# Reordered start of the first MLP product, in-place operand mixing, and late row statistics for half the residual

A Trainium2 kernel in Tile, reviewed for correctness before it was run.

## The reference

~~~python
import jax, jax.numpy as jnp
from jax import lax
import numpy as np
D_MODEL = 2048
BATCH = 1
SEQ = 512
DEPTH = 1
CHUNK = 64
Q_BLOCK = 128
N_MIXERS = 3
RMS_EPS = 1e-6
SB_HEADS = 16
SB_HEAD_DIM = D_MODEL // SB_HEADS
HG_HEADS = 16
HG_KEY_DIM = D_MODEL // HG_HEADS
HG_VAL_DIM = D_MODEL // HG_HEADS
HG_WIDTH = HG_HEADS * HG_KEY_DIM
MLA_HEADS = 16
MLA_NOPE = 128
MLA_ROPE = 64
MLA_V = 128
MLA_Q_RANK = 768
MLA_KV_RANK = 512
ROPE_THETA = 10000.0
D_FF = 4 * D_MODEL
kernel_name = "hybrid_stickbreak_hgrn2_mla_stream"
def _n_layers_of(m):
    return len(range(m, DEPTH, N_MIXERS))
def rms_norm(x, g):
    xf = x.astype(jnp.float32)
    y = xf * lax.rsqrt(jnp.mean(xf * xf, axis=-1, keepdims=True) + RMS_EPS)
    return (y * g.astype(jnp.float32)).astype(x.dtype)
def _sweep_query_blocks(block_fn, queries):
    B, S = queries[0].shape[:2]
    nb = S // Q_BLOCK
    blocked = tuple(a.reshape(B, nb, Q_BLOCK, *a.shape[2:]).swapaxes(0, 1) for a in queries)
    starts = jnp.arange(nb, dtype=jnp.int32) * Q_BLOCK
    out = lax.map(lambda xs: block_fn(xs[0], *xs[1]), (starts, blocked))
    return out.swapaxes(0, 1).reshape(B, S, *out.shape[3:])
def stick_breaking_mixer(h, w_qkv, w_o):
    B, S, _ = h.shape
    qkv = h @ w_qkv
    q, k, v = [a.reshape(B, S, SB_HEADS, SB_HEAD_DIM) for a in jnp.split(qkv, 3, axis=-1)]
    key_idx = jnp.arange(S)
    scale = SB_HEAD_DIM ** -0.5
    def block(q0, qb):
        z = jnp.einsum('bqhd,bkhd->bhqk', qb, k).astype(jnp.float32) * scale
        t = q0 + jnp.arange(Q_BLOCK)
        mask = key_idx[None, :] < t[:, None]
        log_one_minus = jnp.where(mask, -jax.nn.softplus(z), 0.0)
        after = lax.cumsum(log_one_minus, axis=3, reverse=True) - log_one_minus
        A = jnp.where(mask, jnp.exp(jax.nn.log_sigmoid(z) + after), 0.0)
        return jnp.einsum('bhqk,bkhd->bqhd', A.astype(v.dtype), v)
    o = _sweep_query_blocks(block, (q,))
    return o.reshape(B, S, SB_HEADS * SB_HEAD_DIM) @ w_o
def hgrn2_mixer(h, w_in, g_norm, w_o, lb):
    B, S, _ = h.shape
    N = S // CHUNK
    proj = h @ w_in
    q, fz, i, g = jnp.split(proj, [HG_WIDTH, 2 * HG_WIDTH, 2 * HG_WIDTH + HG_HEADS * HG_VAL_DIM], axis=-1)
    fz = fz.astype(jnp.float32)
    log_f = jnp.logaddexp(jnp.log(lb), jnp.log1p(-lb) + jax.nn.log_sigmoid(fz))
    k = (1.0 - lb) * jax.nn.sigmoid(-fz)
    def to_chunks(a, d):
        return a.astype(jnp.float32).reshape(B, N, CHUNK, HG_HEADS, d).transpose(1, 0, 3, 2, 4)
    xs = (to_chunks(q, HG_KEY_DIM), to_chunks(k, HG_KEY_DIM),
          to_chunks(i, HG_VAL_DIM), to_chunks(log_f, HG_KEY_DIM))
    causal = jnp.tril(jnp.ones((CHUNK, CHUNK), dtype=bool))[None, None, :, :, None]
    def step(state, chunk):
        qc, kc, vc, lfc = chunk
        b = jnp.cumsum(lfc, axis=2)
        b_last = b[:, :, -1:, :]
        o_inter = jnp.einsum('bhtc,bhcv->bhtv', qc * jnp.exp(b), state)
        diff = jnp.where(causal, b[:, :, :, None, :] - b[:, :, None, :, :], -jnp.inf)
        scores = jnp.einsum('bhtc,bhsc,bhtsc->bhts', qc, kc, jnp.exp(diff))
        o_intra = jnp.einsum('bhts,bhsv->bhtv', scores, vc)
        new_state = (jnp.exp(b_last[:, :, 0, :])[..., None] * state
                     + jnp.einsum('bhsc,bhsv->bhcv', kc * jnp.exp(b_last - b), vc))
        return new_state, o_inter + o_intra
    state0 = jnp.zeros((B, HG_HEADS, HG_KEY_DIM, HG_VAL_DIM), jnp.float32)
    _, o = lax.scan(step, state0, xs)
    o = o.transpose(1, 0, 3, 2, 4).reshape(B, S, HG_HEADS, HG_VAL_DIM)
    o = o * lax.rsqrt(jnp.mean(o * o, axis=-1, keepdims=True) + RMS_EPS) * g_norm.astype(jnp.float32)
    o = o.reshape(B, S, HG_HEADS * HG_VAL_DIM) * jax.nn.silu(g.astype(jnp.float32))
    return o.astype(h.dtype) @ w_o
def _rope_cos_sin(positions):
    inv_freq = ROPE_THETA ** (-jnp.arange(0, MLA_ROPE, 2, dtype=jnp.float32) / MLA_ROPE)
    ang = positions.astype(jnp.float32)[..., None] * inv_freq
    return jnp.cos(ang), jnp.sin(ang)
def _apply_rope(x, cos, sin):
    x1, x2 = jnp.split(x.astype(jnp.float32), 2, axis=-1)
    return jnp.concatenate([x1 * cos - x2 * sin, x1 * sin + x2 * cos], axis=-1).astype(x.dtype)
def mla_mixer(h, positions, w_dkv, q_norm, kv_norm, w_uq, w_ukv, w_o):
    B, S, _ = h.shape
    c_q, c_kv, k_pe = jnp.split(h @ w_dkv, [MLA_Q_RANK, MLA_Q_RANK + MLA_KV_RANK], axis=-1)
    c_q = rms_norm(c_q, q_norm)
    c_kv = rms_norm(c_kv, kv_norm)
    q = (c_q @ w_uq).reshape(B, S, MLA_HEADS, MLA_NOPE + MLA_ROPE)
    q_nope, q_pe = q[..., :MLA_NOPE], q[..., MLA_NOPE:]
    kv = (c_kv @ w_ukv).reshape(B, S, MLA_HEADS, MLA_NOPE + MLA_V)
    k_nope, v = kv[..., :MLA_NOPE], kv[..., MLA_NOPE:]
    cos, sin = _rope_cos_sin(positions)
    q_pe = _apply_rope(q_pe, cos[:, :, None, :], sin[:, :, None, :])
    k_pe = _apply_rope(k_pe, cos, sin)
    key_chunk = jnp.arange(S) // CHUNK
    scale = (MLA_NOPE + MLA_ROPE) ** -0.5
    def block(q0, qn, qp):
        s = (jnp.einsum('bqhd,bkhd->bhqk', qn, k_nope)
             + jnp.einsum('bqhr,bkr->bhqk', qp, k_pe)).astype(jnp.float32) * scale
        q_chunk = (q0 + jnp.arange(Q_BLOCK)) // CHUNK
        mask = key_chunk[None, :] <= q_chunk[:, None]
        p = jax.nn.softmax(jnp.where(mask, s, -jnp.inf), axis=-1)
        return jnp.einsum('bhqk,bkhd->bqhd', p.astype(v.dtype), v)
    o = _sweep_query_blocks(block, (q_nope, q_pe))
    return o.reshape(B, S, MLA_HEADS * MLA_V) @ w_o
def sq_relu_mlp(h, w1, w2):
    return jnp.square(jax.nn.relu(h @ w1)) @ w2
def setup_inputs(seed: int = 0) -> dict:
    key = jax.random.key(seed)
    ks = jax.random.split(key, 20)
    n_sb, n_hg, n_mla = _n_layers_of(0), _n_layers_of(1), _n_layers_of(2)
    def w(k, shape, fan_in):
        return jax.random.normal(k, shape, jnp.float32) * (fan_in ** -0.5)
    def gain(k, shape):
        return 1.0 + 0.02 * jax.random.normal(k, shape, jnp.float32)
    return {
        "x": jax.random.normal(ks[0], (BATCH, SEQ, D_MODEL), jnp.float32),
        "positions": jnp.broadcast_to(jnp.arange(SEQ, dtype=jnp.int32), (BATCH, SEQ)),
        "norm_mix": gain(ks[1], (DEPTH, D_MODEL)),
        "norm_mlp": gain(ks[2], (DEPTH, D_MODEL)),
        "final_norm": gain(ks[3], (D_MODEL,)),
        "sb_w_qkv": w(ks[4], (n_sb, D_MODEL, 3 * SB_HEADS * SB_HEAD_DIM), D_MODEL),
        "sb_w_o": w(ks[5], (n_sb, SB_HEADS * SB_HEAD_DIM, D_MODEL), SB_HEADS * SB_HEAD_DIM),
        "hg_w_in": w(ks[6], (n_hg, D_MODEL, 3 * HG_WIDTH + HG_HEADS * HG_VAL_DIM), D_MODEL),
        "hg_lb_logits": 0.5 * jax.random.normal(ks[7], (DEPTH, HG_WIDTH), jnp.float32),
        "hg_g_norm": gain(ks[8], (n_hg, HG_VAL_DIM)),
        "hg_w_o": w(ks[9], (n_hg, HG_HEADS * HG_VAL_DIM, D_MODEL), HG_HEADS * HG_VAL_DIM),
        "mla_w_dkv": w(ks[10], (n_mla, D_MODEL, MLA_Q_RANK + MLA_KV_RANK + MLA_ROPE), D_MODEL),
        "mla_q_norm": gain(ks[11], (n_mla, MLA_Q_RANK)),
        "mla_kv_norm": gain(ks[12], (n_mla, MLA_KV_RANK)),
        "mla_w_uq": w(ks[13], (n_mla, MLA_Q_RANK, MLA_HEADS * (MLA_NOPE + MLA_ROPE)), MLA_Q_RANK),
        "mla_w_ukv": w(ks[14], (n_mla, MLA_KV_RANK, MLA_HEADS * (MLA_NOPE + MLA_V)), MLA_KV_RANK),
        "mla_w_o": w(ks[15], (n_mla, MLA_HEADS * MLA_V, D_MODEL), MLA_HEADS * MLA_V),
        "mlp_w1": w(ks[16], (DEPTH, D_MODEL, D_FF), D_MODEL),
        "mlp_w2": w(ks[17], (DEPTH, D_FF, D_MODEL), D_FF),
    }
def reference(x, positions, norm_mix, norm_mlp, final_norm, sb_w_qkv, sb_w_o, hg_w_in,
              hg_lb_logits, hg_g_norm, hg_w_o, mla_w_dkv, mla_q_norm, mla_kv_norm,
              mla_w_uq, mla_w_ukv, mla_w_o, mlp_w1, mlp_w2):
    p_lb = jax.nn.softmax(hg_lb_logits.astype(jnp.float32), axis=0)
    lb_all = jnp.cumsum(p_lb, axis=0) - p_lb[0]
    h = x
    for i in range(DEPTH):
        m, j = i % N_MIXERS, i // N_MIXERS
        a = rms_norm(h, norm_mix[i])
        if m == 0:
            y = stick_breaking_mixer(a, sb_w_qkv[j], sb_w_o[j])
        elif m == 1:
            y = hgrn2_mixer(a, hg_w_in[j], hg_g_norm[j], hg_w_o[j], lb_all[i])
        else:
            y = mla_mixer(a, positions, mla_w_dkv[j], mla_q_norm[j], mla_kv_norm[j],
                          mla_w_uq[j], mla_w_ukv[j], mla_w_o[j])
        h = h + y
        h = h + sq_relu_mlp(rms_norm(h, norm_mlp[i]), mlp_w1[i], mlp_w2[i])
    return rms_norm(h, final_norm)
_drawn_inputs = setup_inputs
def setup_inputs(seed=0):
    import zlib
    import numpy as np
    out = dict(_drawn_inputs(seed))
    spreads = {}
    factors = {'norm_mix': 3.896, 'norm_mlp': 3.344, 'final_norm': 2.939}
    for name, (base, spread) in spreads.items():
        noise = np.random.default_rng([zlib.crc32(name.encode()), seed]).standard_normal(out[name].shape)
        drawn = base * np.exp(spread * noise) if base else spread * noise
        out[name] = __import__('jax').numpy.asarray(drawn.astype(out[name].dtype))
    for name, factor in factors.items():
        out[name] = (out[name] * factor).astype(out[name].dtype)
    return out
~~~

## The kernel before

This version passed the check below.

~~~python
from contextlib import ExitStack
import concourse.bass as bass
import concourse.tile as tile
from concourse import mybir
from concourse._compat import with_exitstack
from concourse.masks import make_identity
F32 = mybir.dt.float32
F32R = mybir.dt.float32r
AF = mybir.ActivationFunctionType
ALU = mybir.AluOpType
PSUM = bass.MemoryType.PSUM
DRAM = bass.MemoryType.DRAM
P = 128
S = 512
D = 2048
DF = 8192
H = 16
NT = S // P
NK = D // P
W = 512
G = 2
EPS = 1e-6
NWARM = 10
class Panel:
    def __init__(self, srcs, nk, acts, weights_still, evac):
        self.srcs = srcs
        self.nk = nk
        self.acts = acts
        self.weights_still = weights_still
        self.evac = evac
@with_exitstack
def trunk_kernel(
    ctx: ExitStack,
    tc: tile.TileContext,
    x: bass.AP,
    x_t: bass.AP,
    g_mix: bass.AP,
    g_mlp: bass.AP,
    g_fin: bass.AP,
    w_qkv: bass.AP,
    w_o: bass.AP,
    w_1: bass.AP,
    w_2: bass.AP,
    out: bass.AP,
):
    nc = tc.nc
    const = ctx.enter_context(tc.tile_pool(name="const", bufs=1))
    tp = ctx.enter_context(tc.tile_pool(name="tp", bufs=60))
    wp = ctx.enter_context(tc.tile_pool(name="wp", bufs=6))
    rp = ctx.enter_context(tc.tile_pool(name="rp", bufs=2))
    acc_a = ctx.enter_context(tc.tile_pool(name="acc_a", bufs=4, space=PSUM))
    dram = ctx.enter_context(tc.tile_pool(name="dram", bufs=1, space=DRAM))
    h_dram = {(tb, n): dram.tile([P, W], F32, name=f"h_{tb}_{n}") for tb in range(NT) for n in range(4)}
    a_dram = {(name, u, i): dram.tile([P, 2, 256], F32, name=f"a{name}_{u}_{i}")
              for name in ("11", "12", "s1", "s4", "s2", "s3", "22") for u in range(DF // 512) for i in range(2)}
    homes = {"more": tp}
    def slot(dt=F32, name="t", pool=None):
        return (pool or tp).tile([P, W], dt, name=name, tag="t")
    def f(ap):
        return ap.bitcast(F32)
    gm = const.tile([P, NK], F32, name="gm")
    gl = const.tile([P, NK], F32, name="gl")
    nc.gpsimd.dma_start(gm, g_mix)
    ones = const.tile([P, P], F32, name="ones")
    nc.vector.memset(ones, 1.0)
    stat = const.tile([P, 64], F32, name="stat")
    nc.scalar.activation(stat[:, 0:1], ones[:, 0:1], AF.Square)
    ident = const.tile([P, P], F32, name="ident")
    make_identity(nc, ident)
    rstd = const.tile([P, NT], F32, name="rstd")
    qs, nqs = stat[:, 12:16], stat[:, 16:20]
    ss_h, ms_h, rho = stat[:, 20:36], stat[:, 36:40], stat[:, 40:44]
    cond, nrho = stat[:, 4:8], stat[:, 8:12]
    ss_f = stat[:, 44:64]
    fin = const.tile([P, 5 * NT], F32, name="fin")
    tmp = const.tile([P, 12], F32, name="tmp")
    def rsqrt(dst, v, t0, t1):
        nc.scalar.activation(t0, v, AF.Sqrt)
        nc.vector.reciprocal(t0, t0)
        nc.vector.tensor_tensor(out=t1, in0=t0, in1=t0, op=ALU.mult)
        nc.vector.tensor_tensor(out=t1, in0=t1, in1=v, op=ALU.mult)
        nc.vector.tensor_scalar(out=t1, in0=t1, scalar1=-0.5, scalar2=1.5, op0=ALU.mult, op1=ALU.add)
        nc.vector.tensor_tensor(out=dst, in0=t0, in1=t1, op=ALU.mult)
    panels, pieces = [], []
    state = {"dma": 0, "split": 0}
    raws, splits = {}, {}
    def add_panel(p):
        panels.append(p)
        p.first_piece = len(pieces)
        for g in range(p.nk // G):
            pieces.append((p, g))
    def halves(i):
        return [slice(j, j + 1) for j in range(G)] if i == 0 else [slice(0, G)]
    def load(n):
        while state["dma"] < min(n, len(pieces)):
            i = state["dma"]
            p, g = pieces[i]
            raw = rp.tile([P, G, W], F32, name="raw", tag="raw")
            at = 0
            for w, r0, c0, width in p.srcs:
                src = w[r0 + g * G * P : r0 + (g + 1) * G * P, c0 : c0 + width]
                src = src.rearrange("(j p) n -> p j n", p=P)
                for js in halves(i):
                    nc.sync.dma_start(raw[:, js, at : at + width], src[:, js, :])
                at += width
            raws[i] = raw
            state["dma"] += 1
    def split(n):
        while state["split"] < min(n, len(pieces)):
            i = state["split"]
            load(i + 1)
            raw = raws.pop(i)
            hi = wp.tile([P, G, W], F32R, name="whi", tag="w")
            lo = wp.tile([P, G, W], F32R, name="wlo", tag="w")
            for js in halves(i):
                nc.scalar.copy(hi[:, js, :], raw[:, js, :])
                nc.vector.tensor_tensor(
                    out=lo[:, js, :], in0=raw[:, js, :], in1=f(hi[:, js, :]), op=ALU.subtract)
            splits[i] = [(hi[:, j, :], lo[:, j, :]) for j in range(G)]
            state["split"] += 1
    def mm3(ps, a, b, start, stop, goes_on=False):
        nc.tensor.matmul(ps, lhsT=a[0], rhs=b[0], start=start, stop=False, skip_group_check=goes_on)
        nc.tensor.matmul(ps, lhsT=a[0], rhs=b[1], start=False, stop=False, skip_group_check=goes_on)
        nc.tensor.matmul(ps, lhsT=a[1], rhs=b[0], start=False, stop=stop, skip_group_check=goes_on)
    def ahead(i):
        split(i + 1)
        load(i + 4)
        split(i + 3)
    def run(p, pool, step=None, steps=1, behind=None):
        banks = [pool.tile([P, W], F32, name=f"acc{b}", tag="acc") for b in range(4)]
        ng = p.nk // G
        for g in range(ng):
            i = p.first_piece + g
            ahead(i)
            if behind and g == ng - 1:
                behind()
            parts = splits.pop(i)
            for b in range(4):
                if step is not None and b % (4 // steps) == 4 // steps - 1:
                    step()
                for j in range(G):
                    k = g * G + j
                    act = p.acts(k)
                    ca = slice(b * P, (b + 1) * P)
                    hi, lo = parts[j]
                    if p.weights_still:
                        a = (hi[:, ca], lo[:, ca])
                        m = act
                    else:
                        a = (act[0][:, ca], act[1][:, ca])
                        m = (hi, lo)
                    mm3(banks[b], a, m, k == 0, k == p.nk - 1)
                if g == ng - 1:
                    p.evac(b, banks[b])
    xT = {}
    o_in = [{} for _ in range(4)]
    qT, kT, vv = {}, {}, {}
    def evac_v(grp):
        def go(tb, ps):
            hi, lo = slot(F32R, "vhi"), slot(F32R, "vlo")
            nc.scalar.activation(hi, ps, AF.Copy, scale=rstd[:, tb : tb + 1])
            nc.vector.scalar_tensor_tensor(
                out=lo, in0=ps, scalar=rstd[:, tb : tb + 1], in1=f(hi), op0=ALU.mult, op1=ALU.subtract)
            vv[grp, tb] = (hi, lo)
        return go
    own = {}
    units = []
    behind = []
    def evac_qk(pair):
        def go(b, ps):
            h = 2 * pair + b % 2
            if b < 2:
                hi, lo = slot(F32R, "qhi"), slot(F32R, "qlo")
                nc.scalar.copy(hi, ps)
                nc.vector.tensor_tensor(out=lo, in0=ps, in1=f(hi), op=ALU.subtract)
                qT[h] = (hi, lo)
            else:
                t, hi, lo = slot(F32, "kt"), slot(F32R, "khi"), slot(F32R, "klo")
                nc.vector.tensor_tensor(out=t, in0=ps, in1=own["rstd_bc"], op=ALU.mult)
                nc.scalar.copy(hi, t)
                nc.vector.tensor_tensor(out=lo, in0=t, in1=f(hi), op=ALU.subtract)
                kT[h] = (hi, lo)
            if b == 3:
                units.extend((hh, qb) for hh in (2 * pair, 2 * pair + 1) for qb in range(NT))
        return go
    hn = {}
    mixes = {}
    half_in = {}
    mixed = {}
    def evac_o(c, q):
        def go(p, m, ps):
            th, nh, sign, last = SINK[p]
            tb, n = 2 * th + m, 2 * q + nh
            if (tb, n) not in hn:
                hn[tb, n] = slot(F32, "h")
                nc.scalar.copy(hn[tb, n], ps)
            else:
                t = hn[tb, n]
                nc.vector.tensor_tensor(out=t, in0=t, in1=ps, op=ALU.add if sign > 0 else ALU.subtract)
            t = hn[tb, n]
            if not last:
                return
            if c == 0:
                nc.gpsimd.dma_start(t, x[tb * P : (tb + 1) * P, n * W : (n + 1) * W], accum_op=ALU.add)
                return
            junk = slot(F32, "junk")
            nc.scalar.activation(junk, t, AF.Square, accum_out=ss_h[:, tb * 4 + n : tb * 4 + n + 1])
            nc.sync.dma_start(h_dram[tb, n], t)
            if m:
                if q:
                    half_ready(th, n)
                elif p == 6:
                    condition()
                    for nn in range(2):
                        for h in range(2):
                            half_ready(h, nn)
        return go
    def half_ready(th, n):
        pairs = (2 * n, 2 * n + 1)
        side.append(lambda: scale_h(th, n))
        for kp in pairs:
            side.append(lambda kp=kp: turn_h(th, kp))
        if th == 0:
            for kp in pairs:
                if kp < 4:
                    mixes[kp] = mix_h(kp)
                side.append(mixes[kp % 4][kp // 4])
        elif n < 2:
            side.extend(mixes[kp][5] for kp in pairs)
        else:
            rest = [[mixes[kp - 4][i] for kp in pairs] for i in (2, 3, 4, 6)]
            if n == 3:
                owed[:] = rest
            else:
                side.extend(t for mine, theirs in zip(rest, owed) for t in theirs + mine)
    owed = []
    def scaled_split(ps, g, k):
        hi, lo = slot(F32R, "thi"), slot(F32R, "tlo")
        nc.scalar.activation(hi, ps, AF.Copy, scale=g[:, k : k + 1])
        nc.vector.scalar_tensor_tensor(
            out=lo, in0=ps, scalar=g[:, k : k + 1], in1=f(hi), op0=ALU.mult, op1=ALU.subtract)
        return hi, lo
    def condition():
        v = tmp[:, 0:4]
        by_n = ss_h.rearrange("p (b n) -> p b n", n=4)
        nc.vector.tensor_tensor(out=v, in0=by_n[:, :, 0], in1=by_n[:, :, 1], op=ALU.add)
        nc.vector.tensor_scalar(out=v, in0=v, scalar1=2.0 / D, scalar2=EPS, op0=ALU.mult, op1=ALU.add)
        nc.scalar.activation(v, v, AF.Sqrt)
        nc.vector.reciprocal(cond, v)
    def token_scales():
        sums, t0 = tmp[:, 8:12], tmp[:, 4:8]
        nc.vector.tensor_reduce(
            out=sums, in_=ss_h.rearrange("p (b n) -> p b n", n=4), axis=mybir.AxisListType.X, op=ALU.add)
        nc.vector.tensor_scalar(out=ms_h, in0=sums, scalar1=1.0 / D, scalar2=EPS, op0=ALU.mult, op1=ALU.add)
        nc.vector.tensor_tensor(out=t0, in0=cond, in1=cond, op=ALU.mult)
        nc.vector.tensor_tensor(out=t0, in0=t0, in1=ms_h, op=ALU.mult)
        nc.vector.reciprocal(rho, t0)
        nc.vector.tensor_scalar(out=nrho, in0=rho, scalar1=-1.0, scalar2=None, op0=ALU.mult)
    hs = {}
    def scale_h(th, n):
        for tb in (2 * th, 2 * th + 1):
            hs[tb, n] = slot(F32, "hs")
            nc.scalar.activation(hs[tb, n], hn[tb, n], AF.Copy, scale=cond[:, tb : tb + 1])
    def turn_h(th, kp):
        n, jj = kp // 2, kp % 2
        tag = "at" if jj else "ot"
        if th == 0:
            tag = "z"
        ps = att_ps.tile([P, 2, 256], F32, name="ht", tag=tag, bufs=2 if tag == "z" else 1)
        for i in range(2):
            c = slice((2 * jj + i) * P, (2 * jj + i + 1) * P)
            for m in range(2):
                nc.tensor.transpose(out=ps[:, i, m * P : (m + 1) * P], in_=hs[2 * th + m, n][:, c], identity=ident)
        t = slot(F32, "hin").rearrange("p (i q) -> p i q", q=256)
        for i in range(2):
            nc.scalar.activation(t[:, i, :], ps[:, i, :], AF.Copy, scale=gl[:, 2 * kp + i : 2 * kp + i + 1])
        half_in[th, kp] = t
    def operand(name):
        pool = homes["more"] if name in ("22h", "22l") else tp
        return slot(F32R, name, pool).rearrange("p (i q) -> p i q", q=256)
    def mix_tasks(blocks, keep):
        got = {}
        def part(name, a):
            hi, lo = operand(name + "h"), operand(name + "l")
            nc.scalar.copy(hi, a)
            nc.vector.tensor_tensor(out=lo, in0=a, in1=f(hi), op=ALU.subtract)
            keep(name, hi, lo)
        def mix(name, a, b, op):
            got[name] = slot(F32, "mix").rearrange("p (i q) -> p i q", q=256)
            nc.vector.tensor_tensor(out=got[name], in0=a, in1=b, op=op)
        def s1():
            mix("s1", blocks(1, 0), blocks(1, 1), ALU.subtract)
            part("s1", got["s1"])
        def s4():
            mix("s2", got["s1"], blocks(0, 0), ALU.subtract)
            mix("s4", blocks(0, 1), got["s2"], ALU.add)
            part("s4", got["s4"])
        def s3():
            mix("s3", blocks(0, 0), blocks(1, 0), ALU.subtract)
            part("s3", got["s3"])
        return [lambda: part("11", blocks(0, 0)), lambda: part("12", blocks(0, 1)), s1, s4,
                lambda: part("s2", got["s2"]), s3, lambda: part("22", blocks(1, 1))]
    def mix_h(jp):
        def keep(name, hi, lo):
            mixed.setdefault(name, {})[jp] = (hi, lo)
        return mix_tasks(lambda th, kh: half_in[th, jp + 4 * kh], keep)
    def mix_a(u, done):
        def keep(name, *parts):
            for i, t in enumerate(parts):
                nc.sync.dma_start(a_dram[name, u, i], f(t))
        return mix_tasks(lambda th, kh: done[th, kh], keep)
    def mix_o(g):
        def keep(name, hi, lo):
            mixed.setdefault(name, {})["o", g] = (hi, lo)
        return mix_tasks(lambda th, kh: o_in[g][th, kh], keep)
    def load_a(c, names):
        for name in names:
            for pl in range(2):
                parts = (operand(name + "h"), operand(name + "l"))
                for i, t in enumerate(parts):
                    nc.sync.dma_start(f(t), a_dram[name, 2 * c + pl, i])
                mixed[name][c, pl] = parts
    ORDER = (
        ("11", "a", "x", (0, 1)),
        ("12", "c", "z", None),
        ("s1", "a", "y", "b"),
        ("s4", "b", "y", (0, 1)),
        ("s2", "a", "x", "c"),
        ("s3", "b", "x", None),
        ("22", "a", "x", None),
    )
    FIRST = {"a": (0, 0), "b": (1, 1), "c": (1, 0)}
    class Unit:
        def __init__(self, block, jn, width, evac):
            self.block, self.jn, self.width, self.evac = block, jn, width, evac
            self.raw, self.acc = {}, {}
        def fetch(self, chain):
            for pc in range(2):
                pool, tag = {"a": (homes["r"], "ra"), "b": (homes["r"], "rb"), "c": (rp, "raw")}[chain]
                t = pool.tile([P, self.jn, self.width], F32, name=tag, tag=tag,
                              bufs={"a": 4, "b": 2, "c": 2}[chain])
                nc.sync.dma_start(t, self.block(*FIRST[chain], pc))
                self.raw[chain, pc] = t
    units2 = []
    order = []
    ready = {}
    done = {"split": 0, "run": 0}
    def split2(upto):
        while done["split"] < min(upto, len(order)):
            i = done["split"]
            n, p = order[i]
            u, (_, chain, _, more) = units2[n], ORDER[p]
            parts = []
            for pc in range(2):
                raw = u.raw[chain, pc]
                hi = wp.tile([P, u.jn, u.width], F32R, name="whi", tag="w")
                lo = wp.tile([P, u.jn, u.width], F32R, name="wlo", tag="w")
                nc.scalar.copy(hi, raw)
                nc.vector.tensor_tensor(out=lo, in0=raw, in1=f(hi), op=ALU.subtract)
                parts.append((hi, lo))
                if more == "c" and n <= NO:
                    nc.gpsimd.dma_start(raw, u.block(*FIRST["c"], pc), accum_op=ALU.add)
                elif more in ("b", "c"):
                    nc.vector.tensor_tensor(out=raw, in0=raw, in1=u.raw[more, pc], op=ALU.add)
                elif more:
                    nc.gpsimd.dma_start(raw, u.block(*more, pc), accum_op=ALU.add)
            ready[i] = parts
            done["split"] += 1
            for number, chain, ahead_by in ((4, "c", 1), (5, "b", 1), (6, "a", 2)):
                if p == number and n + ahead_by < len(units2):
                    units2[n + ahead_by].fetch(chain)
    side = []
    def run2(count, pools, pace=1, step=None):
        for _ in range(count):
            i = done["run"]
            done["run"] += 1
            un, p = order[i]
            u, still = units2[un], NO <= un < END1
            n = 256 if still else W
            left, _, name, _ = ORDER[p]
            split2(i + 2)
            parts = ready.pop(i)
            fresh = (name, 0) not in u.acc
            for s in range(2):
                if fresh:
                    u.acc[name, s] = pools[name].tile([P, W], F32, name="acc2", tag="acc")
                ps = u.acc[name, s][:, 0:n]
                cs = slice(s * P, (s + 1) * P)
                for j in range(2 * u.jn):
                    hi, lo = (t[:, j % u.jn, :] for t in parts[j // u.jn])
                    ah, al = (t[:, j % 2, :] for t in mixed[left][u.key(j)])
                    start, stop = fresh and j == 0, j == 2 * u.jn - 1
                    if still:
                        mm3(ps, (hi[:, cs], lo[:, cs]), (ah, al), start, stop, True)
                    else:
                        mm3(ps, (ah[:, cs], al[:, cs]), (hi, lo), start, stop, True)
                u.evac(p, s, ps)
                if step:
                    step()
                for _ in range(pace):
                    if side:
                        go = side.pop(0)
                        if go:
                            go()
            if (un, p) in afterwards:
                afterwards[un, p]()
    afterwards = {}
    def evac_1(u):
        got, done = {}, {}
        tasks = mix_a(u, done)
        def tile_of(name):
            if name not in got:
                pool = homes["more"] if name == "y1" else tp
                got[name] = slot(F32, name, pool).rearrange("p (i q) -> p i q", q=256)
            return got[name]
        def store(t, th, kh):
            nc.scalar.activation(t, t, AF.Square)
            done[th, kh] = t
            if (th, kh) == (1, 0):
                side.extend([tasks[2], None, tasks[3], None, None, tasks[4], None, tasks[5], None])
            else:
                side.append(tasks[{(0, 0): 0, (0, 1): 1, (1, 1): 6}[th, kh]])
        def go(p, s, ps):
            if p == 0:
                nc.scalar.copy(tile_of("p1")[:, s, :], ps)
            elif p == 1:
                c = tile_of("p1")
                nc.vector.tensor_tensor(out=c[:, s, :], in0=ps, in1=c[:, s, :], op=ALU.add)
                if s:
                    nc.scalar.activation(c, c, AF.Relu)
                    store(c, 0, 0)
            elif p == 2:
                nc.scalar.copy(tile_of("y1")[:, s, :], ps)
            elif p == 3:
                got["y", s] = ps
            elif p == 4:
                c = tile_of("u2")
                nc.scalar.copy(c[:, s, :], ps)
                nc.vector.tensor_tensor(out=c[:, s, :], in0=got["y", s], in1=c[:, s, :], op=ALU.subtract)
                if s:
                    nc.scalar.activation(c, c, AF.Relu)
                    store(c, 0, 1)
            elif p == 5:
                c = tile_of("y1")
                nc.vector.tensor_tensor(out=c[:, s, :], in0=c[:, s, :], in1=ps, op=ALU.subtract)
                if s:
                    nc.scalar.activation(c, c, AF.Relu)
                    store(c, 1, 1)
            elif p == 6:
                c = tile_of("c21")
                nc.scalar.activation(c[:, s, :], ps, AF.Relu)
                if s:
                    store(c, 1, 0)
        return go
    SINK = ((0, 0, 1, False), (0, 0, 1, True), (1, 1, 1, False), (0, 1, 1, False), (0, 1, -1, True), (1, 1, -1, True),
            (1, 0, 1, True))
    def evac_2(c, q):
        def go(p, m, ps):
            th, nh, sign, last = SINK[p]
            tb, n = 2 * th + m, 2 * q + nh
            t = hn[tb, n]
            by = (rho if sign > 0 else nrho)[:, tb : tb + 1]
            nc.vector.scalar_tensor_tensor(out=t, in0=ps, scalar=by, in1=t, op0=ALU.mult, op1=ALU.add)
            if last and c == NC2 - 1:
                final(tb, n)
        return go
    def final(tb, n):
        t = hn[tb, n]
        ends = 3 if tb < 2 else 2
        at = tb * 5 + (4 if n == ends else n)
        junk = slot(F32, "junk")
        nc.scalar.activation(junk, t, AF.Square, accum_out=ss_f[:, at : at + 1])
        if n != ends:
            nc.gpsimd.tensor_tensor(out=t, in0=t, in1=g_bc[n], op=ALU.mult)
        if n == 5 - ends:
            base = fin[:, tb : tb + 1]
            nc.vector.tensor_reduce(
                out=base, in_=ss_f[:, tb * 5 : tb * 5 + 4], axis=mybir.AxisListType.X, op=ALU.add)
            nc.vector.tensor_scalar(out=base, in0=base, scalar1=1.0 / D, scalar2=EPS, op0=ALU.mult, op1=ALU.add)
        if n == ends:
            finish(tb)
    g_bc = {}
    def load_h(ns):
        for n in ns:
            for tb in range(NT):
                hn[tb, n] = slot(F32, "h")
                nc.sync.dma_start(hn[tb, n], h_dram[tb, n])
    def load_gain():
        for n in range(4):
            g_bc[n] = slot(F32, "gain")
            nc.scalar.dma_start(g_bc[n], g_fin[:, n * W : (n + 1) * W].broadcast_to([P, W]))
            nc.gpsimd.tensor_scalar(out=g_bc[n], in0=g_bc[n], scalar1=-0.5, scalar2=None, op0=ALU.mult)
        nc.vector.memset(ss_f, 0.0)
    def first_weights():
        units2[0].fetch("c")
        split2(1)
    def finish(tb):
        ends = 3 if tb < 2 else 2
        base, v, t0, t1, r = (fin[:, 4 * i + tb : 4 * i + tb + 1] for i in range(5))
        last = ss_f[:, tb * 5 + 4 : tb * 5 + 5]
        nc.scalar.activation(t0, last, AF.Sqrt, scale=1.0 / D, bias=base)
        nc.vector.tensor_scalar(out=v, in0=last, scalar1=1.0 / D, scalar2=base, op0=ALU.mult, op1=ALU.add)
        nc.vector.reciprocal(t0, t0)
        nc.vector.scalar_tensor_tensor(out=t1, in0=t0, scalar=v, in1=t0, op0=ALU.mult, op1=ALU.mult)
        nc.vector.scalar_tensor_tensor(out=r, in0=t1, scalar=-3.0, in1=t0, op0=ALU.add, op1=ALU.mult)
        for n in (ends, 0, 5 - ends, 1):
            y = hn[tb, n]
            if n == ends:
                nc.vector.scalar_tensor_tensor(out=y, in0=y, scalar=r, in1=g_bc[n], op0=ALU.mult, op1=ALU.mult)
            elif n < 2:
                nc.scalar.activation(y, y, AF.Copy, scale=r)
            else:
                nc.vector.tensor_scalar(out=y, in0=y, scalar1=r, scalar2=None, op0=ALU.mult)
            queue = nc.scalar if n < 2 else nc.sync
            queue.dma_start(out[tb * P : (tb + 1) * P, n * W : (n + 1) * W], y)
    x_acts = xT.__getitem__
    qkv_panels = []
    for grp in range(4):
        p = Panel([(w_qkv, 0, 2 * D + grp * W, W)], NK, x_acts, False, evac_v(grp))
        add_panel(p)
        qkv_panels.append(p)
        for pair in (2 * grp, 2 * grp + 1):
            p = Panel([(w_qkv, 0, pair * 256, 256), (w_qkv, 0, D + pair * 256, 256)], NK, x_acts, True, evac_qk(pair))
            add_panel(p)
            qkv_panels.append(p)
    N1 = DF // 512
    NC2 = DF // 1024
    def unit_1(u):
        def block(kh, nh, pc):
            r, c = kh * 1024 + pc * 512, u * 512 + nh * 256
            return w_1[r : r + 512, c : c + 256].rearrange("(j p) n -> p j n", p=P)
        x = Unit(block, 4, 256, evac_1(u))
        x.key = lambda j: j // 2
        return x
    def unit_2(w, c, q, evac, key):
        def block(kh, nh, pc):
            r, cc = 512 * (2 * c + pc) + 256 * kh, 1024 * q + 512 * nh
            return w[r : r + 256, cc : cc + 512].rearrange("(j p) n -> p j n", p=P)
        x = Unit(block, 2, W, evac(c, q))
        x.key = lambda j: key(c, j // 2)
        return x
    NO = 4
    END1 = NO + N1
    units2.extend(unit_2(w_o, c, q, evac_o, lambda c, j: ("o", 2 * c + j)) for c in range(2) for q in range(2))
    units2.extend(unit_1(u) for u in range(N1))
    units2.extend(unit_2(w_2, c, q, evac_2, lambda c, j: (c, j)) for c in range(NC2) for q in range(2))
    order.append((0, 0))
    for un in range(len(units2)):
        order.extend((un, p) for p in range(1, 5))
        if un + 1 < len(units2) and un != NO:
            order.append((un + 1, 0))
        order.extend((un, p) for p in range(5, 7))
        if un == NO - 1:
            order.append((NO + 1, 0))
    attention = ExitStack()
    apool = attention.enter_context(tc.tile_pool(name="ap", bufs=2, side="right"))
    own["first"] = apool.tile([P, S], F32, name="first", tag="first", bufs=1)
    nc.gpsimd.memset(own["first"], 0.0)
    nc.gpsimd.tensor_copy(own["first"][:, 0:P], ident)
    own["rstd_bc"] = apool.tile([P, S], F32, name="rstd_bc", tag="rstd_bc", bufs=1)
    with tc.tile_pool(name="att_ps", bufs=1, space=PSUM) as att_ps:
        with tc.tile_pool(name="xp", bufs=3) as xp:
            sq = xp.tile([P, G, S], F32, name="sq", tag="sq", bufs=1)
            warm = att_ps.tile([P, W], F32, name="warm", tag="z", bufs=2)
            for _ in range(NWARM):
                nc.tensor.matmul(warm[:, 0:P], lhsT=ones, rhs=ones, start=True, stop=True)
            def square(c, xc):
                if c == 0:
                    nc.scalar.activation(sq, xc, AF.Square)
                else:
                    x2 = xp.tile([P, G, S], F32, name="x2", tag="x2", bufs=1)
                    nc.scalar.activation(x2, xc, AF.Square)
                    nc.vector.tensor_tensor(out=sq, in0=sq, in1=x2, op=ALU.add)
            for c in range(NK // G):
                xc = xp.tile([P, G, S], F32, name="xc", tag="xc")
                rows = x_t[c * G * P : (c + 1) * G * P, :].rearrange("(j p) t -> p j t", p=P)
                if c == 0:
                    for j in range(G):
                        nc.sync.dma_start(xc[:, j, :], rows[:, j, :])
                        if j == 0:
                            load(1)
                else:
                    nc.sync.dma_start(xc, rows)
                for j in range(G):
                    xT[c * G + j] = scaled_split(xc[:, j, :], gm, c * G + j)
                if c < 2:
                    split(c + 1)
                square(c, xc)
            nc.vector.tensor_tensor(out=sq[:, 0, :], in0=sq[:, 0, :], in1=sq[:, 1, :], op=ALU.add)
            def stats():
                ps = att_ps.tile([P, W], F32, name="bc", tag="z", bufs=2)
                nc.tensor.matmul(ps, lhsT=ones, rhs=sq[:, 0, :], start=True, stop=True)
                v, t0, t1 = (xp.tile([P, S], F32, name=n, tag="xq") for n in ("v", "t0", "t1"))
                nc.vector.tensor_scalar(out=v, in0=ps, scalar1=1.0 / D, scalar2=EPS, op0=ALU.mult, op1=ALU.add)
                rstd_bc = own["rstd_bc"]
                rsqrt(rstd_bc, v, t0, t1)
                for tb in range(NT):
                    c = slice(tb * P, (tb + 1) * P)
                    nc.vector.tensor_tensor(out=t0[:, c], in0=rstd_bc[:, c], in1=ident, op=ALU.mult)
                nc.vector.tensor_reduce(
                    out=rstd, in_=t0.rearrange("p (b q) -> p b q", q=P), axis=mybir.AxisListType.X, op=ALU.add)
                nc.vector.tensor_scalar(out=qs, in0=rstd, scalar1=float(P) ** -0.5, scalar2=None, op0=ALU.mult)
                nc.vector.tensor_scalar(out=nqs, in0=qs, scalar1=-1.0, scalar2=None, op0=ALU.mult)
            later = [None] * 4 + [stats]
            def once():
                if later:
                    go = later.pop(0)
                    if go:
                        go()
            nc.sync.dma_start(gl, g_mlp)
            run(qkv_panels[0], acc_a, once)
        homes["r"] = ctx.enter_context(tc.tile_pool(name="ra", bufs=4))
        with attention:
            at_hi, at_lo = {}, {}
            def scores(u):
                h, qb = u
                n = S - qb * P
                q, k = qT[h], kT[h]
                z = att_ps.tile([P, W], F32, name="z", tag="z", bufs=2)
                qc, kc = slice(qb * P, (qb + 1) * P), slice(qb * P, S)
                mm3(z[:, 0:n], (q[0][:, qc], q[1][:, qc]), (k[0][:, kc], k[1][:, kc]), True, True)
                rest = apool.tile([P, S + 1], F32, name="rest", tag="rest")
                beta = apool.tile([P, S], F32, name="beta", tag="beta")
                nc.gpsimd.memset(rest[:, 0:1], 0.0)
                nc.scalar.activation(rest[:, 1 : n + 1], z[:, 0:n], AF.Sigmoid, scale=nqs[:, qb : qb + 1])
                nc.scalar.activation(beta[:, 0:n], z[:, 0:n], AF.Sigmoid, scale=qs[:, qb : qb + 1])
                nc.vector.tensor_tensor_scan(
                    out=rest[:, 1 : n + 1], data0=rest[:, 1 : n + 1], data1=own["first"][:, 0:n],
                    initial=0.0, op0=ALU.mult, op1=ALU.max)
                nc.vector.tensor_tensor(out=beta[:, 0:n], in0=beta[:, 0:n], in1=rest[:, 0:n], op=ALU.mult)
                return u, beta
            def turn(u, beta):
                h, qb = u
                n = S - qb * P
                ps = att_ps.tile([P, W], F32, name="at", tag="at")
                for kb in range(NT - qb):
                    nc.tensor.transpose(
                        out=ps[:, kb * P : (kb + 1) * P], in_=beta[:, kb * P : (kb + 1) * P], identity=ident)
                if qb == 0:
                    at_hi[h] = apool.tile([P, 13, P], F32R, name="athi", tag="athi", bufs=1)
                    at_lo[h] = apool.tile([P, 13, P], F32R, name="atlo", tag="atlo", bufs=1)
                d = slice(4 * qb, 3 * qb + 4)
                nc.scalar.copy(at_hi[h][:, d, :], ps[:, 0:n].rearrange("p (b q) -> p b q", q=P))
                nc.vector.tensor_tensor(
                    out=at_lo[h][:, d, :], in0=ps[:, 0:n].rearrange("p (b q) -> p b q", q=P),
                    in1=f(at_hi[h][:, d, :]), op=ALU.subtract)
                if qb == NT - 1:
                    weighed.append(h)
            def values(h):
                ps = att_ps.tile([P, W], F32, name="ot", tag="ot")
                hc = slice((h % 4) * P, (h % 4 + 1) * P)
                for kb in range(NT - 1, -1, -1):
                    v = vv[h // 4, kb]
                    blocks = slice(kb, 4 * kb + 1, 3)
                    mm3(ps[:, 0 : (kb + 1) * P], (v[0][:, hc], v[1][:, hc]),
                        (at_hi[h][:, blocks, :], at_lo[h][:, blocks, :]), kb == NT - 1, kb == 0)
                g, kh, i = h // 4, h % 4 // 2, h % 2
                for th in range(2):
                    if i == 0:
                        o_in[g][th, kh] = slot(F32, "oin").rearrange("p (i q) -> p i q", q=256)
                    nc.scalar.copy(o_in[g][th, kh][:, i, :], ps[:, th * 256 : (th + 1) * 256])
                if h % 4 == 3:
                    tasks = mix_o(g)
                    if g % 2 == 0:
                        owed_o[:] = tasks
                    else:
                        side.extend(t for both in zip(owed_o, tasks) for t in both)
            weighed, owed_o = [], []
            def step():
                if weighed:
                    values(weighed.pop(0))
                if len(behind) == 2 or (behind and not units):
                    turn(*behind.pop(0))
                if units:
                    behind.append(scores(units.pop(0)))
            for p in qkv_panels[1:-1]:
                run(p, acc_a, step, 2)
            units2[0].fetch("a")
            units2[0].fetch("b")
            units2[1].fetch("a")
            def step_on():
                step()
                if side:
                    side.pop(0)()
            run(qkv_panels[-1], acc_a, step_on, 2, behind=first_weights)
            one = {"x": acc_a, "y": acc_a, "z": acc_a}
            run2(8, one, 0, step)
            while units or behind or weighed:
                step()
        homes["more"] = ctx.enter_context(tc.tile_pool(name="more", bufs=12, side="right"))
        run2(order.index((NO - 1, 1)) - done["run"], one, 1)
        run2(1, one, 2)
        run2(order.index((NO + 1, 0)) + 1 - done["run"], one, 3)
    with tc.tile_pool(name="acc_b", bufs=4, space=PSUM) as acc_b:
        pools = {"x": acc_a, "y": acc_b, "z": acc_b}
        def begin(names, ns):
            def go():
                load_h(ns)
                load_a(0, names)
            return go
        last = END1 - 1
        for p, names, ns in ((0, ("11",), ()), (1, ("12",), (0,)), (2, ("s1",), (1,)), (3, ("s4", "s2"), ()),
                             (4, ("s3", "22"), ()), (5, (), (2,)), (6, (), (3,))):
            afterwards[last, p] = begin(names, ns)
        for c in range(1, NC2):
            def queue_loads(c=c):
                for name, *_ in ORDER:
                    side.extend([lambda name=name: load_a(c, (name,)), None])
            afterwards[END1 + 2 * (c - 1), 5] = queue_loads
        afterwards[END1 + 2 * NC2 - 3, 5] = load_gain
        run2(1, pools, pace=2)
        token_scales()
        run2(5, pools, pace=2)
        run2(len(order) - done["run"], pools)
def kernel(x, norm_mix, norm_mlp, final_norm, sb_w_qkv, sb_w_o, mlp_w1, mlp_w2, **unused):
    import numpy as np
    import concourse.bacc as bacc
    from concourse.bass_utils import run_bass_kernel_spmd
    def columns(g):
        return np.ascontiguousarray(np.asarray(g).reshape(NK, P).T)
    arrays = {
        "x": np.ascontiguousarray(np.asarray(x)[0, ::-1, :]),
        "x_t": np.ascontiguousarray(np.asarray(x)[0, ::-1, :].T),
        "g_mix": columns(norm_mix),
        "g_mlp": columns(norm_mlp),
        "g_fin": np.ascontiguousarray(np.asarray(final_norm).reshape(1, D)),
        "w_qkv": np.ascontiguousarray(np.asarray(sb_w_qkv)[0]),
        "w_o": np.ascontiguousarray(np.asarray(sb_w_o)[0]),
        "w_1": np.ascontiguousarray(np.asarray(mlp_w1)[0]),
        "w_2": np.ascontiguousarray(np.asarray(mlp_w2)[0]),
    }
    nc = bacc.Bacc("TRN2", target_bir_lowering=False, num_devices=1)
    args = [
        nc.dram_tensor(name + "_dram", a.shape, mybir.dt.from_np(a.dtype), kind="ExternalInput").ap()
        for name, a in arrays.items()
    ]
    y = nc.dram_tensor("y_dram", (S, D), F32, kind="ExternalOutput").ap()
    with tile.TileContext(nc) as tc:
        trunk_kernel(tc, *args, y)
    r = run_bass_kernel_spmd(nc, [{name + "_dram": a for name, a in arrays.items()}], core_ids=[0])
    got = r.results[0]["y_dram"]
    return np.ascontiguousarray(got[::-1, :])[None]
~~~

## The change

The change shortens the transition from the output projection to the MLP. Pass 1 of the second `w_1` unit moves ahead of pass 2 of the first, so the tensor engine has work that needs only the "12" operands while the remaining mixes are made. The "c" weights of that unit are fetched earlier, and unit `NO` adds its "b" block by accumulating DMA. Squares of the last two column blocks leave the busy stretch: `square_late` reads them back from `h_dram` during later units, with `token_scales` after them. The mixes s2 and s4 reuse existing tiles, and half of the late scaling moves to the vector engine.

~~~diff
--- before.py
+++ after.py
@@ -202,11 +202,11 @@
                 return
             if c == 0:
                 nc.gpsimd.dma_start(t, x[tb * P : (tb + 1) * P, n * W : (n + 1) * W], accum_op=ALU.add)
                 return
-            junk = slot(F32, "junk")
-            nc.scalar.activation(junk, t, AF.Square, accum_out=ss_h[:, tb * 4 + n : tb * 4 + n + 1])
             nc.sync.dma_start(h_dram[tb, n], t)
+            if q == 0:
+                square_h(tb, n, t)
             if m:
                 if q:
                     half_ready(th, n)
                 elif p == 6:
@@ -214,8 +214,15 @@
                     for nn in range(2):
                         for h in range(2):
                             half_ready(h, nn)
         return go
+    def square_h(tb, n, t):
+        junk = slot(F32, "junk")
+        nc.scalar.activation(junk, t, AF.Square, accum_out=ss_h[:, tb * 4 + n : tb * 4 + n + 1])
+    def square_late(tb, n):
+        t = slot(F32, "h", homes["more"])
+        nc.sync.dma_start(t, h_dram[tb, n])
+        nc.scalar.activation(t, t, AF.Square, accum_out=ss_h[:, tb * 4 + n : tb * 4 + n + 1])
     def half_ready(th, n):
         pairs = (2 * n, 2 * n + 1)
         side.append(lambda: scale_h(th, n))
         for kp in pairs:
@@ -231,9 +238,10 @@
             rest = [[mixes[kp - 4][i] for kp in pairs] for i in (2, 3, 4, 6)]
             if n == 3:
                 owed[:] = rest
             else:
-                side.extend(t for mine, theirs in zip(rest, owed) for t in theirs + mine)
+                ends = [theirs + mine for mine, theirs in zip(rest, owed)]
+                side.extend(t for tasks in ends for t in tasks)
     owed = []
     def scaled_split(ps, g, k):
         hi, lo = slot(F32R, "thi"), slot(F32R, "tlo")
         nc.scalar.activation(hi, ps, AF.Copy, scale=g[:, k : k + 1])
@@ -259,9 +267,13 @@
     hs = {}
     def scale_h(th, n):
         for tb in (2 * th, 2 * th + 1):
             hs[tb, n] = slot(F32, "hs")
-            nc.scalar.activation(hs[tb, n], hn[tb, n], AF.Copy, scale=cond[:, tb : tb + 1])
+            if n > 1 and tb % 2:
+                nc.vector.tensor_scalar(
+                    out=hs[tb, n], in0=hn[tb, n], scalar1=cond[:, tb : tb + 1], scalar2=None, op0=ALU.mult)
+            else:
+                nc.scalar.activation(hs[tb, n], hn[tb, n], AF.Copy, scale=cond[:, tb : tb + 1])
     def turn_h(th, kp):
         n, jj = kp // 2, kp % 2
         tag = "at" if jj else "ot"
         if th == 0:
@@ -284,17 +296,17 @@
             hi, lo = operand(name + "h"), operand(name + "l")
             nc.scalar.copy(hi, a)
             nc.vector.tensor_tensor(out=lo, in0=a, in1=f(hi), op=ALU.subtract)
             keep(name, hi, lo)
-        def mix(name, a, b, op):
-            got[name] = slot(F32, "mix").rearrange("p (i q) -> p i q", q=256)
+        def mix(name, a, b, op, over=None):
+            got[name] = over if over is not None else slot(F32, "mix").rearrange("p (i q) -> p i q", q=256)
             nc.vector.tensor_tensor(out=got[name], in0=a, in1=b, op=op)
         def s1():
             mix("s1", blocks(1, 0), blocks(1, 1), ALU.subtract)
             part("s1", got["s1"])
         def s4():
-            mix("s2", got["s1"], blocks(0, 0), ALU.subtract)
-            mix("s4", blocks(0, 1), got["s2"], ALU.add)
+            mix("s2", got["s1"], blocks(0, 0), ALU.subtract, got["s1"])
+            mix("s4", blocks(0, 1), got["s2"], ALU.add, blocks(0, 1))
             part("s4", got["s4"])
         def s3():
             mix("s3", blocks(0, 0), blocks(1, 0), ALU.subtract)
             part("s3", got["s3"])
@@ -359,15 +371,17 @@
                 nc.vector.tensor_tensor(out=lo, in0=raw, in1=f(hi), op=ALU.subtract)
                 parts.append((hi, lo))
                 if more == "c" and n <= NO:
                     nc.gpsimd.dma_start(raw, u.block(*FIRST["c"], pc), accum_op=ALU.add)
+                elif more == "b" and n == NO:
+                    nc.gpsimd.dma_start(raw, u.block(*FIRST["b"], pc), accum_op=ALU.add)
                 elif more in ("b", "c"):
                     nc.vector.tensor_tensor(out=raw, in0=raw, in1=u.raw[more, pc], op=ALU.add)
                 elif more:
                     nc.gpsimd.dma_start(raw, u.block(*more, pc), accum_op=ALU.add)
             ready[i] = parts
             done["split"] += 1
-            for number, chain, ahead_by in ((4, "c", 1), (5, "b", 1), (6, "a", 2)):
+            for number, chain, ahead_by in ((1 if n == NO else 4, "c", 1), (5, "b", 1), (6, "a", 2)):
                 if p == number and n + ahead_by < len(units2):
                     units2[n + ahead_by].fetch(chain)
     side = []
     def run2(count, pools, pace=1, step=None):
@@ -545,14 +559,14 @@
     units2.extend(unit_1(u) for u in range(N1))
     units2.extend(unit_2(w_2, c, q, evac_2, lambda c, j: (c, j)) for c in range(NC2) for q in range(2))
     order.append((0, 0))
     for un in range(len(units2)):
-        order.extend((un, p) for p in range(1, 5))
+        if un == NO:
+            order.extend([(NO + 1, 0), (NO, 1), (NO + 1, 1)])
+        order.extend((un, p) for p in range(1, 5) if (un, p) not in order)
         if un + 1 < len(units2) and un != NO:
             order.append((un + 1, 0))
         order.extend((un, p) for p in range(5, 7))
-        if un == NO - 1:
-            order.append((NO + 1, 0))
     attention = ExitStack()
     apool = attention.enter_context(tc.tile_pool(name="ap", bufs=2, side="right"))
     own["first"] = apool.tile([P, S], F32, name="first", tag="first", bufs=1)
     nc.gpsimd.memset(own["first"], 0.0)
@@ -707,11 +721,12 @@
                 for name, *_ in ORDER:
                     side.extend([lambda name=name: load_a(c, (name,)), None])
             afterwards[END1 + 2 * (c - 1), 5] = queue_loads
         afterwards[END1 + 2 * NC2 - 3, 5] = load_gain
-        run2(1, pools, pace=2)
-        token_scales()
-        run2(5, pools, pace=2)
+        for i in range(2 * NT):
+            afterwards[NO + 4 + i, 1] = lambda i=i: square_late(i // 2, 2 + i % 2)
+        afterwards[NO + 4 + 2 * NT, 1] = token_scales
+        run2(6, pools, pace=2)
         run2(len(order) - done["run"], pools)
 def kernel(x, norm_mix, norm_mlp, final_norm, sb_w_qkv, sb_w_o, mlp_w1, mlp_w2, **unused):
     import numpy as np
     import concourse.bacc as bacc
~~~

## The check

The check is the build for the chip, then a run in the instruction-level simulator with its race detector on. The run must end, and the outputs must be finite and agree with the reference within bounds. The ways it can end:

A. it passes
B. a data race: two accesses to the same memory (SBUF, PSUM or DRAM) that nothing orders, a PSUM bank conflict among them
C. a semaphore race: a wait that different increments can meet, or an increment or clear that is not ordered with a wait and can change what the wait sees
D. deadlock or hang: instructions wait on each other for ever, whether the build finds the cycle, the simulator stops, or the run times out
E. NaN or inf turns up in an output or on the way
F. wrong values: finite, but they differ from the reference by more than the check allows
G. a read of memory that was never written or still holds another tile's data, or an access out of bounds
H. the build refuses the kernel: no space, an operand or instruction that the hardware rules do not allow, or a check of the builder such as low-precision accumulation
I. the chip stops the program with an error

## The review, before the run

**Order list.** The new sequence around `NO` = 4 is (4,0), (3,5), (3,6), (5,0), (4,1), (5,1), (4,2), (4,3), (4,4), (4,5), (4,6), (5,2) and so on. The filter `if (un, p) not in order` drops only (4,1) and (5,1), so each of the 252 steps appears once. `order.index((NO + 1, 0))` is 29, so the split between the two PSUM phases is unchanged.

**In-place mixing (least trusted place).** `mix("s4", blocks(0, 1), got["s2"], ALU.add, blocks(0, 1))` destroys a tile that `part("12", ...)` also reads, so "12" must be traced first.
- `mix_o` queues tasks in index order.
- `mix_a` appends task 1 at p=4 and task 3 at p=6.
- `mix_h` appends "12" at (3,1) and (3,4); the s4 tasks follow at (3,6).

`side` is FIFO, so "12" always precedes s4. No later task reads block (0,1). `got["s1"]` is split before s2 overwrites it, and s2 is still in that tile when its own part runs.

**Side queue.** At (4,1) ten tasks remain: two s4, four s2 and four "22". Pace 2 gives four pops per step. s4 and two s2 finish in (4,1), the other s2 and two "22" in (5,1), and the rest in (4,2). All s1 were popped by (5,0). Every `mixed[left][u.key(j)]` lookup is filled; (5,1) needs only "12", as (4,1) does.

**Raw weights.**
- "raw" has two slots. Unit 4's c is used only at p=1, because its p=4 addition is a DMA (`n <= NO`). Fetching c(5) after that split is therefore safe, and (4,4) no longer fetches it. Unit 5's c is kept until split (5,4), which fetches c(6).
- "rb": b(5) is fetched at split (4,5), before (5,2).
- "ra": a(4) and a(5) fill four slots; a(6) comes after split (4,6).
- The DMA with `FIRST["b"]` adds block (1,1). That equals the old `u.raw["b"]`, since b is modified only at p=3.

**PSUM.** `acc_a` holds x(4) and x(5), four banks. `acc_b` takes z(4) and z(5); y(4) waits for z(4), which is released once (4,1) is evacuated. x(6) comes after x(4) is released at (4,6). No two open groups share a bank.

**tp slots, 60.** Before the sixteen final mixes there are 24 operands, 16 `half_in` tiles and two "p1" tiles, plus a few `hn`/`hs`. The peak is about 55 and settles at 50. Reuse of tiles and the dropped junk tiles only lower the earlier count.

**more slots, 12.** The persistent "22" operands take eight. At (8,1) to (15,1) the previous unit's y1 and "22" parts have been released, and the next y1 starts at p=2. `square_late` takes a ninth slot and frees it after the activation.

**Statistics.** `condition()` reads only n=0 and n=1, which `square_h` writes for q == 0 before the call. The eight `square_late` calls give tb 0..3 with n 2 and 3, filling the other columns of `ss_h`. `token_scales` runs after (16,1); `rho` and `nrho` are first used in unit 20. The `afterwards` keys (8..16, 1) do not collide with those of unit 19 or later.

**DRAM.** `h_dram` is a pool tile, written once after the last accumulation and read by `square_late` and then `load_h`. The framework orders write before reads, as it already did for `load_h`.

**Weight splits.** Split (5,1) sits in the code before the matmuls of (4,1), and eight "w" tiles want six slots. The excess waits on matmuls that do not depend on it, as in every earlier step, so no cycle forms.

**Numerics.** `tensor_scalar` by `cond` is the same fp32 product as the activation. The squares use the same stored values.

Chances: A 0.91, B 0.015, C 0.005, D 0.025, E 0.005, F 0.015, G 0.01, H 0.01, I 0.005.

Forecast: A

## The result

The version passed the check. It also gave the right result on a Trainium2 chip.

## Which parts matter

Each of these was run through the same check:

- the change without its part at lines 206 to 209 (from `junk = slot(F32, "junk")`) of the kernel before: passed the check
- the change without its part at lines 295 to 363 (from `mix("s2", got["s1"], blocks(0, 0), ALU.subtract)`) of the kernel before: passed the check

## Why

The check passed. The reasons below are read from the code, except where a run with a part left out is named.

**In-place mixes.** `mix("s4", blocks(0, 1), got["s2"], ALU.add, blocks(0, 1))` overwrites a tile that `part("12", blocks(0, 1))` also reads.
- `side` is popped from the front. "12" is queued before s4 in all three users: in list order for `mix_o`, at p=4 against p=6 for `mix_a`, and at (3,1) and (3,4) against (3,6) for `mix_h`.
- No later task reads block (0,1). s3 reads (0,0) and (1,0); "22" reads (1,1).
- `got["s1"]` is split by `part("s1", got["s1"])` before s2 overwrites it.
- Had s4 been queued before "12", the "12" operand would have held finite wrong values (not run).

The version without the part at lines 295 to 363 passed. By its line range, that part covers these in-place outputs and the new accumulating branch for "b". Neither is needed for correctness, and the extra "mix" tiles still fit.

**The "c" weights.** Tag "raw" has two slots, and (5,1) now runs before (4,2). Step (5,0) is index 29, so running it splits index 30, (4,1). The `1 if n == NO else 4` in the fetch list then fetches c(5), and running (4,1) splits (5,1), which reads it.
- c(4) has no later reader, because its p=4 addition goes through `if more == "c" and n <= NO`, a DMA.
- With the fetch left at 4, the lookup of `u.raw` for unit 5's "c" would have failed while the kernel was built (not run).
- With `n < NO`, c(4) would still be read at split (4,4). That comes later in code than c(5)'s request for its slot and the (5,1) split that needs c(5): a likely slot deadlock (not run).

**The "b" weights.** b(4) is first modified after split (4,3), so adding `FIRST["b"]` from DRAM at split (4,2) gives the same sum.

**PSUM.** Each accumulator is one full bank. x(4) and x(5) fill the four banks of `acc_a`; z(4) and z(5) fill those of `acc_b`. The Trainium skill, "PSUM — Partial Sum Buffer", states that a first matmul clears accumulate bits over its whole bank in the quadrants it writes. The opening of z(5) therefore cannot disturb the open x groups. y(4) takes a bank only after a z is evacuated.

**Operands in time.** Ten tasks are left after (5,0): two s4, four s2 and four "22". (4,1) and (5,1) read only "12", which is ready. Pace 2 pops four per step, so s4 is made during (4,1), s2 by (5,1) and "22" by (4,2), each before its first matmul. The three last scale and turn tasks are popped at (3,6). No transpose is left when `att_ps` closes.

**Statistics.** `condition()` reads only n=0 and n=1, written by `square_h` before the call at (2,6). The eight `square_late` calls sit at (8,1) to (15,1) and fill n=2 and n=3. `token_scales` follows at (16,1), and `rho` is first used in unit 20. Each reload reads an `h_dram` tile whose write comes earlier in the code.
- Had `token_scales` stayed after (4,1), it would have read eight columns never written (not run).

The version without the part at lines 206 to 209 passed as well. By its line range it squares all four column blocks at evacuation, and `square_late` then rewrites half of them.

**Not settled.** Neither run removes the new order, the moved fetch or the late schedule, so their need for each other rests on the trace alone. The exact slot peaks in `tp` and `more` are also unmeasured.

## On a chip

For accumulating DMAs such as the new one into unit `NO`'s raw tiles, the Trainium skill, "DMA: Bandwidth & Descriptors", says another DMA's write landing between an accumulate's read and its write is lost unless the earlier DMA's semaphore is awaited. Here the result states that the version was also right on a Trainium2 chip; no timing was shown, so whether the change is faster is open.

## The review in hindsight

The forecast of A was right. The step that decided it was tracing the readers of the overwritten tile in all three users: "`side` is FIFO, so "12" always precedes s4." The second was the "raw" slot count, "its p=4 addition is a DMA (`n <= NO`)", which closes one place where the new order could have starved two slots.

One step was looser than it reads. "At (8,1) to (15,1) the previous unit's y1 and "22" parts have been released" infers release from code position. The "22" slots come free only when their stores to `a_dram` end. What the code shows is that every reader of those tiles is traced before `square_late` asks for a slot, so a late store means a wait and not a cycle. The conclusion stands.

## What to carry to other kernels

When a change writes a result over one of its inputs, list every reader of that input in every caller and show from the queue's order that each comes first. When steps are reordered, redo the fetch points and slot counts for each prefetched buffer, including whether an old buffer still has a reader after the new fetch. When a statistic is computed in late pieces, check that all pieces are written before the combining step and that the step precedes its first use.
